# Two model blocks: gated linear attention, sparse attention, recurrence, attention, feed-forward

A Trainium2 kernel in Tile, and a series of changes to it. Each change is traced through the code, then its result is given.

The kernel keeps the activations `x` feature-major in SBUF and streams most weight matrices as units through the class `Stream`. Each unit is loaded into a `wraw` tile and split by the ScalarE and VectorE into a high part `whi` and a low part `wlo`, and `mm3` multiplies with three matmuls per block. `W.get()` hands units out strictly in packing order, traces the deferred PSUM evacuations with `flush`, and advances background generators by a fixed number of steps per unit. PSUM tiles come in tags "a" and "m" with four slots each; tag "m" serves the gate tiles `pg` and the accumulators of `acc4`. Reads and writes are ordered by dependencies recorded in the order in which the Python code traces them, so a read traced before its producer sees the older contents.

## The inputs

The reference program's inputs, by name, type and shape:

~~~text
x: float32 [1, 256, 1024]
meta: float32 [16, 1024]
norm_mix: float32 [2, 1024]
norm_ffn: float32 [2, 1024]
norm_final: float32 [1024]
gla_w_in: float32 [1, 1024, 3072]
gla_w_a1: float32 [1, 1024, 16]
gla_w_a2: float32 [1, 16, 512]
gla_b_a: float32 [1, 512]
gla_g_out: float32 [1, 1024]
gla_w_out: float32 [1, 1024, 1024]
dsa_w_in: float32 [1, 1024, 1864]
dsa_g_kv: float32 [1, 256]
dsa_w_uk: float32 [1, 8, 256, 128]
dsa_w_uv: float32 [1, 8, 256, 128]
dsa_w_out: float32 [1, 1024, 1024]
rel_bias: float32 [32, 8]
ffn_w_in: float32 [2, 1024, 5632]
ffn_w_out: float32 [2, 2816, 1024]
a_norm_2: float32 [1, 1024]
a_w_in_2: float32 [1, 1024, 2048]
a_conv_w_2: float32 [1, 4, 1024]
a_conv_b_2: float32 [1, 1024]
a_w_gate_2: float32 [1, 8, 128, 256]
a_b_gate_2: float32 [1, 8, 256]
a_lambda_2: float32 [1, 1024]
a_w_out_2: float32 [1, 1024, 1024]
kv_norm_2: float32 [1024]
w_kv_2: float32 [1024, 2048]
k_norm_2: float32 [64]
b_norm_2: float32 [1, 1024]
b_w_q_2: float32 [1, 1024, 1024]
b_q_norm_2: float32 [1, 64]
b_rel_bias_2: float32 [1, 16, 192]
b_w_o_2: float32 [1, 1024, 1024]
mlp_norm_2: float32 [2, 1024]
w_up_2: float32 [2, 1024, 4096]
w_down_2: float32 [2, 4096, 1024]
~~~

## The kernel

This version passes the check below. Parts that the changes do not touch are left out, as marked.

~~~python
import math
from contextlib import ExitStack
import numpy as np
import concourse.bass as bass
import concourse.tile as tile
from concourse import mybir
from concourse._compat import with_exitstack
F32 = mybir.dt.float32
F32R = mybir.dt.float32r
AF = mybir.ActivationFunctionType
OP = mybir.AluOpType
AX = mybir.AxisListType
PSUM = bass.MemoryType.PSUM
DRAM = bass.MemoryType.DRAM
D = 1024
KT = D // 128
NM = 16
S = 256
T = NM + S
EPS = 1e-6
TOK = ((0, 16), (16, 144), (144, 272))
NFF = 22
NEG = -1.0e30
OUT_KEY = -3.0e38
TAKEN = -3.4e38
NREL1 = T + S - 1
NREL2 = 2 * S - 1
CST = {}
# ... lines 29 to 39 left out
CST_W = _c
class Stream:
    RING = 7
# ... lines 43 to 58 left out
    def load_to(self, g):
        while self.nd <= min(g, len(self.groups) - 1):
            i = self.nd
            off, w = self.goff[i]
            raw = self.raw_pool.tile([128, 1024], F32, name="wraw")
# ... lines 64 to 67 left out
    def hi_to(self, j):
        while self.nh <= min(j, len(self.units) - 1):
            i = self.nh
            w = self.units[i]
            g, c = self.where[i]
            self.load_to(g)
            raw = self.raws[g][:, c:c + w]
            hi = self.hi_pool.tile([128, 1024], F32R, name="whi")
            self.nc.scalar.activation(hi[:, :w], raw, AF.Copy)
            self.parts[i] = (hi, None)
            self.nh += 1
    def lo_to(self, j):
        while self.nl <= min(j, len(self.units) - 1):
            i = self.nl
            self.hi_to(i)
            w = self.units[i]
            g, c = self.where[i]
            raw, hi = self.raws[g][:, c:c + w], self.parts[i][0]
            lo = self.lo_pool.tile([128, 1024], F32R, name="wlo")
            self.nc.vector.tensor_tensor(lo[:, :w], raw, f32(hi[:, :w]), op=OP.subtract)
            self.parts[i] = (hi, lo)
            self.nl += 1
            if i + 1 == len(self.units) or self.where[i + 1][0] != g:
                del self.raws[g]
                self.load_to(g + self.raw_bufs)
    def get(self, n=1):
        p = self.pos
        self.lo_to(p + n - 1)
        self.flush()
        top = min(self.RING - 1, n + 4)
        self.hi_to(p + top)
        self.lo_to(p + top - 1)
        self.pos += n
        for b in list(self.back):
            for _ in range(b[1] * n):
                if next(b[0], self) is self:
                    self.back.remove(b)
                    break
        r = [self.parts.pop(i) for i in range(p, p + n)]
        return r[0] if n == 1 else r
    def defer(self, fn, *args):
        self.late.append((fn, args))
    def background(self, gen, rate=1):
        self.back.append((gen, rate))
    def drain(self):
        for gen, _ in self.back:
            for _ in gen:
                pass
        self.back = []
    def flush(self):
        late, self.late = self.late, []
        for fn, args in late:
            fn(*args)
def f32(ap):
    return ap.bitcast(F32)
@with_exitstack
def two_blocks_kernel(ctx: ExitStack, tc, w_flat, units, groups, cst_d, h_d, b_rel_d, wg_d, out_d, upto=None):
    nc = tc.nc
    act, dve, pool, pe = nc.scalar, nc.vector, nc.gpsimd, nc.tensor
    consts = ctx.enter_context(tc.tile_pool(name="consts", bufs=1))
    raw_p = ctx.enter_context(tc.tile_pool(name="wraw", bufs=4))
    hi_p = ctx.enter_context(tc.tile_pool(name="whi", bufs=Stream.RING))
    lo_p = ctx.enter_context(tc.tile_pool(name="wlo", bufs=Stream.RING))
    xp = ctx.enter_context(tc.tile_pool(name="xp", bufs=2))
    sm = ctx.enter_context(tc.tile_pool(name="sm", bufs=2))
    psp = ctx.enter_context(tc.tile_pool(name="psp", bufs=4, space=PSUM))
    drp = ctx.enter_context(tc.tile_pool(name="drp", bufs=1, space=DRAM))
    ctx.enter_context(tc.manual_schedule())
    def ps(tag="a"):
        return psp.tile([128, 512], F32, name="ps_" + tag, tag=tag)
    def mm3(out, wh, wl, ah, al, start, stop):
        pe.matmul(out, wh, ah, start=start, stop=False, skip_group_check=True)
        pe.matmul(out, wh, al, start=False, stop=False, skip_group_check=True)
        pe.matmul(out, wl, ah, start=False, stop=stop, skip_group_check=True)
    def two(ap):
        return ap.rearrange("p (a b) -> p a b", a=2)
    W = Stream(nc, w_flat, units, groups, raw_p, hi_p, lo_p)
    x = consts.tile([128, KT, T], F32, name="x")
    keep, gla_w, rel_w = CST["wa1"][0], CST["rel_bias"][0], CST_W
    cst = consts.tile([128, keep], F32, name="cst")
# ... lines 148 to 153 left out
    W.load_to(3)
    def C(name, a=0, b=None, base=0, src=None):
        o, w = CST[name]
        o -= base
        return (cst if src is None else src)[:, o + a:o + (w if b is None else b)]
    ident, rev = C("ident"), C("rev")
    ones = consts.tile([128, 128], F32, name="ones")
    pool.memset(ones, 1.0)
    epsc = consts.tile([128, 1], F32, name="epsc")
    pool.memset(epsc, EPS)
    one_col = ones[:, 0:1]
    gfa = consts.tile([128, 8], F32, name="gfa")
    gf2 = consts.tile([128, 8], F32, name="gf2")
    def split(h, lo, src):
        act.activation(h, src, AF.Copy)
        dve.tensor_tensor(lo, src, f32(h), op=OP.subtract)
    class Norm:
        def __init__(self, n, gain):
            self.n, self.c0, self.gain = n, T - n, gain
            self.xh = xp.tile([128, KT, T], F32R, name="xh")
            self.xl = xp.tile([128, KT, T], F32R, name="xl")
            self.ssq = sm.tile([128, T], F32, name="ssq")
        def ops(self, k):
            return self.xh[:, k, :self.n], self.xl[:, k, :self.n]
        def parts(self, k0, nk=1):
            for k in range(k0, k0 + nk):
                g = self.gain[:, k:k + 1]
                xk = x[:, k, self.c0:]
                h, lo = self.ops(k)
                act.activation(h, xk, AF.Copy, scale=g)
                dve.scalar_tensor_tensor(lo, xk, g, f32(h), op0=OP.mult, op1=OP.subtract)
        def squares(self, k0, nk=1):
            for k in range(k0, k0 + nk):
                self.square(k, self.ssq)
        def feed(self, k0, nk=1):
            self.parts(k0, nk)
            if k0:
                self.squares(self.done, k0 - self.done)
            self.done = k0
            if k0 + nk == KT:
                self.squares(k0, nk)
        def square(self, k, ssq, **scale):
            n, c0 = self.n, self.c0
            if k == 0:
                act.activation(ssq[:, :n], x[:, k, c0:], AF.Square, **scale)
            else:
                sq = sm.tile([128, T], F32, name="sq", bufs=3)
                act.activation(sq[:, :n], x[:, k, c0:], AF.Square, **scale)
                pool.tensor_tensor(ssq[:, :n], ssq[:, :n], sq[:, :n], op=OP.add)
        def total(self, ssq):
            p = ps("m")
            pe.matmul(p[:, :self.n], ones, ssq[:, :self.n], start=True, stop=True)
            return p
        def finish(self):
            n = self.n
            p = self.total(self.ssq)
            sd = sm.tile([128, T], F32, name="sd", bufs=1)
            self.s = sm.tile([128, T], F32, name="sB")
            act.activation(sd[:, :n], p[:, :n], AF.Sqrt, bias=epsc, scale=1.0 / D)
            dve.reciprocal(self.s[:, :n], sd[:, :n])
            return self.s
        def s2(self):
            return self.s[:, None, :self.n].to_broadcast([128, 2, self.n])
    class Given:
        def __init__(self, yh, yl, n):
            self.yh, self.yl, self.n = yh, yl, n
        def ops(self, k):
            return self.yh[:, k, :self.n], self.yl[:, k, :self.n]
    def unit_mm(nm, hl, out, ks=range(KT), m=128, st=True, c0=0):
        for k in ks:
            h, lo = nm.ops(k)
            mm3(out, hl[0][:, m * k:m * k + m], hl[1][:, m * k:m * k + m], h[:, c0:], lo[:, c0:],
                k == 0 and st, k == KT - 1)
    def group4(nm, outs, mid=None, after=1):
        hls = W.get(4)
        for i, ks in enumerate(((0, 1, 2, 3), (4, 5), (6, 7))):
            for hl, (out, m, st, c0) in zip(hls, outs):
                unit_mm(nm, hl, out, ks, m, st, c0)
            if i == after and mid is not None:
                mid()
    def wide4():
        pp = [ps() for _ in range(4)]
        return pp, [(p[:, :T], 128, True, 0) for p in pp]
    def narrow4():
        pp = [ps() for _ in range(2)]
        return pp, [(pp[j // 2][:, 256 * (j % 2):256 * (j % 2) + 256], 128, j % 2 == 0, 0) for j in range(4)]
    def narrow2(nm, c0=0):
        p = ps()
        for j in range(2):
            unit_mm(nm, W.get(), p[:, 256 * j:256 * j + 256], c0=c0)
        return p
    def mid_out():
        W.flush()
        nc.sync.dma_start(out_d, x[:, :, NM:])
    def acc4():
        return [two(ps("m")) for _ in range(4)]
    def rows_unit(acc, hl, h, lo, first):
        for n in range(8):
            sl = slice(128 * n, 128 * n + 128)
            mm3(acc[n // 2][:, n % 2], hl[0][:, sl], hl[1][:, sl], h, lo, first and n % 2 == 0, False)
    def rows_last(acc, ops, done):
        hls = W.get(2)
        for n2 in range(4):
            for n in (2 * n2, 2 * n2 + 1):
                for i, (hl, (h, lo)) in enumerate(zip(hls, ops)):
                    sl = slice(128 * n, 128 * n + 128)
                    mm3(acc[n2][:, n % 2], hl[0][:, sl], hl[1][:, sl], h, lo, False, i == 1)
            done(n2)
    def residual_pair(acc, n2, nxt):
        xk = x[:, 2 * n2:2 * n2 + 2, NM:]
        dve.tensor_tensor(xk, xk, acc[n2], op=OP.add)
        if nxt is not None:
            nxt.feed(2 * n2, 2)
        else:
            nc.sync.dma_start(out_d[:, 2 * n2:2 * n2 + 2], xk)
    def residual_tile(k, p, nxt):
        xk = x[:, k, T - nxt.n:]
        dve.tensor_tensor(xk, xk, p[:, :nxt.n], op=OP.add)
        nxt.feed(k)
# ... lines 273 to 278 left out
    for k in range(1, KT):
        sq0 = sm.tile([128, T], F32, name="sq", bufs=3)
# ... lines 281 to 284 left out
    c1 = consts.tile([128, 8], F32, name="c1")
    elam = consts.tile([128, 8], F32, name="elam")
    c1n = consts.tile([128, 8], F32, name="c1n")
    def decay_rate():
        lam, z = C("lam"), elam
        w = consts.tile([128, 8], F32, name="lw")
        w2 = consts.tile([128, 8], F32, name="lw2")
        p = consts.tile([128, 8], F32, name="lp")
# ... lines 293 to 317 left out
    rel_s = drp.tile([8, NREL1 + 1], F32, name="rel_s")
    rel_m = drp.tile([128, 8, NREL1 + 1], F32, name="rel_m")
    def gla():
        with tc.tile_pool(name="gla", bufs=1) as ar:
            gc = ar.tile([128, gla_w - keep], F32, name="gc")
            act.dma_start(gc, cst_d[:, keep:gla_w])
            rc = ar.tile([32, rel_w - gla_w], F32, name="rc", tag="S", bufs=2)
            act.dma_start(rc, cst_d[:32, gla_w:])
            kT = ar.tile([128, 4, T], F32, name="kT")
            qT = ar.tile([128, 4, T], F32, name="qT")
            ktok = ar.tile([128, 3, 512], F32, name="ktok")
            vtok = ar.tile([128, 3, 1024], F32, name="vtok")
            sr = ar.tile([128, KT, T], F32, name="sr")
            lad = ar.tile([128, 2, 3, 512], F32, name="lad", tag="g12")
            la, dec = lad[:, 0], lad[:, 1]
            dect = ar.tile([128, 4, 6], F32, name="dect")
            a1 = ar.tile([33, T], F32, name="a1")
            def G(name):
                return C(name, base=keep, src=gc)
            pool.memset(a1[0:32], 0.0)
            pool.memset(a1[32:33], 1.0)
            yh = xp.tile([128, KT, T], F32R, name="xh")
            yl = xp.tile([128, KT, T], F32R, name="xl")
            wa1h = ar.tile([128, 128], F32R, name="wa1h")
            wa1l = ar.tile([128, 128], F32R, name="wa1l")
            split(wa1h, wa1l, G("wa1"))
            def low_rank():
                pa = ps("m")
                for k in range(KT):
                    h, lo = n0.ops(k)
                    mm3(pa[:16, :T], wa1h[:, 16 * k:16 * k + 16], wa1l[:, 16 * k:16 * k + 16], h, lo,
                        k == 0, k == KT - 1)
                dve.tensor_tensor(a1[0:16], pa[:16, :T], n0.s[0:16], op=OP.mult)
# ... lines 351 to 365 left out
            def suffix(t):
                a, b = TOK[t]
                m = b - a
                pD = ps("m")
                pe.matmul(pD[:m], G("later")[:m, :m], la[:m, t], start=True, stop=True)
                act.activation(dec[:m, t], pD[:m], AF.Exp)
            def totals():
                pt = ps("m")
                for t, (a, b) in enumerate(TOK):
                    for h in range(4):
                        pe.matmul(pt[:, 6 * h + 2 * t:6 * h + 2 * t + 2], la[:b - a, t, 128 * h:128 * h + 128],
                                  G("chunk")[:b - a], start=True, stop=True)
                act.activation(dect.rearrange("p a b -> p (a b)"), pt[:, :24], AF.Exp)
            def k_tok(t):
                a, b = TOK[t]
                m = b - a
                p = ps("m")
                for h in range(4):
                    pe.transpose(p[:m, 128 * h:128 * h + 128], kT[:, h, a:b], ident)
                dve.tensor_tensor(ktok[:m, t], p[:m], dec[:m, t], op=OP.mult)
            def rel_table():
                tab = ar.tile([8, NREL1 + 1], F32, name="rel_tab", tag="S", bufs=2)
# ... lines 388 to 396 left out
            def v_unit(i):
                p = ps()
                unit_mm(n0, W.get(), p[:, :T])
                def evac():
                    vts[i] = ar.tile([128, T], F32, name="vT", bufs=4)
                    dve.tensor_tensor(vts[i], p[:, :T], n0.s, op=OP.mult)
                W.defer(evac)
# ... lines 404 to 414 left out
            def q_unit(i):
                p = ps()
                unit_mm(n0, W.get(), p[:, :T])
                W.defer(lambda: dve.scalar_tensor_tensor(qT[:, i], p[:, :T], 128.0 ** -0.5, n0.s,
                                                         op0=OP.mult, op1=OP.mult))
            def r_unit(i):
                p = ps()
                unit_mm(n0, W.get(), p[:, :T])
                def evac():
                    r = sm.tile([128, T], F32, name="rs", bufs=3)
                    dve.tensor_tensor(r, p[:, :T], n0.s, op=OP.mult)
                    act.activation(sr[:, i], r, AF.Silu)
                W.defer(evac)
            CH = [(0, 0, 16, 0), (1, 0, 64, 2), (1, 64, 64, 3), (2, 0, 64, 4), (2, 64, 64, 5)]
            SS = {}
            def states(h):
                s = ar.tile([128, 5, 256], F32, name="S", bufs=2)
# ... lines 432 to 445 left out
            ssq = sm.tile([128, 4, 3], F32, name="ssq43", bufs=1)
            rso = sm.tile([128, 4, 3], F32, name="rso", bufs=1)
            pool.memset(ssq, 1.0)
            def outputs(h):
# ... lines 450 to 460 left out
                for t, (a, b) in enumerate(TOK):
                    m = b - a
                    scr = sm.tile([128, T], F32, name="rs", bufs=3)
                    act.activation(scr[:m, :256], on[:m, t, cs], AF.Square, accum_out=ssq[:m, h, t:t + 1])
            def norms(h0):
                sd = sm.tile([128, 2, 3], F32, name="sd4")
                act.activation(sd, ssq[:, h0:h0 + 2], AF.Sqrt, bias=epsc, scale=1.0 / 256)
                dve.reciprocal(rso[:, h0:h0 + 2], sd)
                for h in (h0, h0 + 1):
                    for t, (a, b) in enumerate(TOK):
                        o = on[:b - a, t, 256 * h:256 * h + 256]
                        dve.tensor_scalar(o, o, rso[:b - a, h, t:t + 1], None, op0=OP.mult)
            def y_tiles(h):
                ks = (2 * h, 2 * h + 1)
                ys = []
                for k in ks:
# ... lines 477 to 479 left out
                    y = sm.tile([128, T], F32, name="rs", bufs=3)
# ... lines 481 to 504 left out
            for i in range(1, 8):
# ... lines 506 to 509 left out
                if i % 2 == 0:
                    v_tok(h)
                    if h >= 1:
                        if on is None:
                            on = ar.tile([128, 3, 1024], F32, name="on", tag="g12")
# ... lines 515 to 551 left out
    def gated(ar, nm, n, pg, pu, hh, hl_):
        t1 = ar.tile([128, T], F32, name="t1", bufs=2)
        sg = ar.tile([128, T], F32, name="sg", bufs=2)
        dve.tensor_tensor(t1[:, :n], pg, nm.s[:, :n], op=OP.mult)
        act.activation(sg[:, :n], t1[:, :n], AF.Silu)
        def rest():
            u = ar.tile([128, T], F32, name="u", bufs=2)
            dve.tensor_tensor(u[:, :n], pu, nm.s[:, :n], op=OP.mult)
            dve.tensor_tensor(u[:, :n], u[:, :n], sg[:, :n], op=OP.mult)
            split(hh, hl_, u[:, :n])
        W.defer(rest)
    def ffn_wide(nm, nxt_gain):
        with tc.tile_pool(name="ffn1", bufs=1) as ar:
            hh = ar.tile([128, NFF, T], F32R, name="hh")
            hl_ = ar.tile([128, NFF, T], F32R, name="hl")
# ... lines 567 to 590 left out
    def softmax_rows(ar, lg, spans):
        mx = sm.tile([128, 2], F32, name="mx", bufs=3)
        den = sm.tile([128, 2], F32, name="den", bufs=3)
        rd = sm.tile([128, 2], F32, name="rd", bufs=3)
# ... lines 595 to 602 left out
    def dsa():
        nm = n2
        QT = ((0, 0, 144), (1, 144, 272))
        with tc.tile_pool(name="dsa", bufs=1) as ar:
            bias = ar.tile([128, 8, 416], F32, name="bias")
            rm = rel_m[:]
            L = NREL1 + 1
# ... lines 610 to 612 left out
            kd = ar.tile([128, T], F32, name="kd")
            wt = ar.tile([128, S], F32, name="wt")
            wtok = ar.tile([128, 2, 8], F32, name="wtok")
            craw = ar.tile([128, 2, T], F32, name="craw")
            cn = ar.tile([128, 2, T], F32, name="cn")
            ch = ar.tile([128, 2, T], F32R, name="ch")
            cl = ar.tile([128, 2, T], F32R, name="cl")
            qi = ar.tile([128, 4, S], F32, name="qi")
            qT = ar.tile([128, 8, S], F32, name="qT")
            kT = ar.tile([128, 8, T], F32, name="kT")
            vt = ar.tile([128, 3, 1024], F32, name="vt")
            sc = ar.tile([128, 416], F32, name="sc")
            cs = sm.tile([128, T], F32, name="ssq")
# ... lines 626 to 630 left out
            def evac_first():
                dve.tensor_tensor(kd[0:64], pk[:64, :T], sB[0:64], op=OP.mult)
                dve.tensor_tensor(wt[64:72], pk[64:72, NM:T], sB[64:72, NM:], op=OP.mult)
                dve.tensor_tensor(qi[:, 0:2], two(pq0), sB2, op=OP.mult)
# ... lines 635 to 641 left out
            def evac_c():
                for j in range(2):
                    dve.tensor_tensor(craw[:, j], pc[j][:, :T], sB, op=OP.mult)
                act.activation(cn, craw, AF.Square)
                pool.tensor_tensor(cs, cn[:, 0], cn[:, 1], op=OP.add)
            W.defer(evac_c)
            def q_pair(i):
                p = narrow2(nm, c0=NM)
                W.defer(lambda: dve.tensor_tensor(qT[:, 2 * i:2 * i + 2], two(p), sB2, op=OP.mult))
# ... lines 651 to 658 left out
            def latents():
                pn = ps("m")
                pe.matmul(pn[:, :T], ones, cs, start=True, stop=True)
                csd = sm.tile([128, T], F32, name="sd", bufs=1)
                cr = sm.tile([128, T], F32, name="cr", bufs=1)
# ... lines 664 to 669 left out
            def score(h):
# ... lines 671 to 675 left out
                rl = ar.tile([128, 416], F32, name="lg", bufs=3)
# ... lines 677 to 683 left out
            def topk():
                dve.memset(sc[0:64, 80:144], OUT_KEY)
                dve.memset(sc[0:64, 144 + 208:416], OUT_KEY)
                for r in range(8):
                    ms = [sm.tile([128, 8], F32, name="m8", bufs=4) for _ in QT]
# ... lines 689 to 726 left out
            yh = xp.tile([128, KT, T], F32R, name="xh")
            yl = xp.tile([128, KT, T], F32R, name="xl")
# ... lines 729 to 731 left out
            def logits(h):
                p = ps()
                for t, o, n in QT:
                    pe.matmul(p[:, o:o + n], qT[:, h, 128 * t:128 * t + 128], kT[:, h, :n], start=True, stop=True)
                lg = ar.tile([128, 416], F32, name="lg", bufs=3)
                dve.scalar_tensor_tensor(lg, p[:, :416], scale, bias[:, h], op0=OP.mult, op1=OP.add)
                softmax_rows(ar, lg, QT)
                st[h] = lg
            def trans(h):
# ... lines 741 to 747 left out
                pt = ar.tile([128, 384], F32, name="pt", bufs=2)
                pm = ar.tile([16, 256], F32, name="pm", bufs=2)
# ... lines 750 to 752 left out
            def av(h):
                pt, pm, p = st.pop(h)
                sl = slice(128 * h, 128 * h + 128)
                for o, v, m, st_ in ((p[:, 0:256], vt[:16, 0, sl], pm, True), (p[:, 0:256], vt[:, 1, sl], pt[:, 0:256], False),
                                     (p[:, 128:256], vt[:, 2, sl], pt[:, 256:384], False)):
                    pe.matmul(o, v, m, start=st_, stop=not st_, skip_group_check=True)
                split(yh[:, h, :S], yl[:, h, :S], p[:, :256])
            W.flush()
            values(0)
            W.drain()
            logits(0)
            values(1)
# ... lines 765 to 774 left out
            nxt = Norm(S, C("n_ffn1"))
            rows_last(acc, [yy.ops(6), yy.ops(7)], lambda n2: residual_pair(acc, n2, nxt))
            return nxt
    n3 = dsa()
    if upto == "dsa":
        return mid_out()
    def ffn_narrow(nm, nxt):
        with tc.tile_pool(name="ffn2", bufs=1) as ar:
            hid = {}
            def pair(f, pg, pu):
                h = ar.tile([128, S], F32R, name="hh", bufs=4)
                lo = ar.tile([128, S], F32R, name="hl", bufs=4)
                W.defer(gated, ar, nm, S, pg, pu, h, lo)
                hid[f] = h, lo
            pp, outs = narrow4()
# ... lines 790 to 792 left out
            acc = acc4()
            W.background(decay_rate())
            for f in range(2, NFF):
                p = narrow2(nm)
                W.flush()
                rows_unit(acc, W.get(), *hid.pop(f - 2), f == 2)
                pair(f, p[:, :S], p[:, S:])
            W.flush()
            W.flush()
            rows_last(acc, [hid.pop(NFF - 2), hid.pop(NFF - 1)], lambda n2: residual_pair(acc, n2, nxt))
    def mlp(nm, nxt, name):
        with tc.tile_pool(name=name, bufs=1) as ar:
            hid = {}
            def pair(i, p):
                t = ar.tile([128, 2, S], F32, name="t", bufs=2)
                h = ar.tile([128, 2, S], F32, name="h", bufs=2)
                hh = ar.tile([128, 2, S], F32R, name="hh", bufs=3)
                hl_ = ar.tile([128, 2, S], F32R, name="hl", bufs=3)
                dve.tensor_tensor(t, two(p), nm.s2(), op=OP.mult)
                dve.scalar_tensor_tensor(h, t, 0.0, t, op0=OP.max, op1=OP.mult)
                split(hh, hl_, h)
                for j in range(2):
                    hid[2 * i + j] = hh[:, j], hl_[:, j]
            pp, outs = narrow4()
            group4(nm, outs, mid=nm.finish)
            for i in range(2):
                W.defer(pair, i, pp[i])
            acc = acc4()
            for i in range(2, 16):
                p = narrow2(nm)
                W.defer(pair, i, p)
                for j in range(2):
                    hl = W.get()
                    rows_unit(acc, hl, *hid.pop(2 * i - 4 + j), i == 2 and j == 0)
            for j in range(28, 30):
                hl = W.get()
                rows_unit(acc, hl, *hid.pop(j), False)
            rows_last(acc, [hid.pop(30), hid.pop(31)], lambda n2: residual_pair(acc, n2, nxt))
    class FinalNorm(Norm):
        def __init__(self):
            Norm.__init__(self, S, gfa)
            self.ssq2 = sm.tile([128, T], F32, name="ssq2", bufs=1)
        def squares(self, k0, nk=1):
            n, c0 = self.n, self.c0
            for k in range(k0, k0 + nk):
                g = gf2[:, k:k + 1]
                sq = self.ssq if k == 0 else sm.tile([128, T], F32, name="sq", bufs=3)
                act.activation(sq[:, :n], x[:, k, c0:], AF.Square)
                if k == 0:
                    dve.tensor_scalar(self.ssq2[:, :n], sq[:, :n], g, None, op0=OP.mult)
                else:
                    dve.scalar_tensor_tensor(self.ssq2[:, :n], sq[:, :n], g, self.ssq2[:, :n],
                                             op0=OP.mult, op1=OP.add)
                    pool.tensor_tensor(self.ssq[:, :n], self.ssq[:, :n], sq[:, :n], op=OP.add)
        def finish(self):
            s = Norm.finish(self)
# ... lines 849 to 851 left out
            t = sm.tile([128, T], F32, name="sd", bufs=1)
# ... lines 853 to 855 left out
            r = sm.tile([128, T], F32, name="cr", bufs=1)
            dve.reciprocal(r[:, :n], t[:, :n])
            self.s = sm.tile([128, T], F32, name="s12", bufs=1)
# ... lines 859 to 864 left out
    def lru():
        nm = n4
        with tc.tile_pool(name="lru", bufs=1) as ar:
            xr = ar.tile([128, 8, S], F32, name="xr")
            rg = ar.tile([128, 8, S], F32, name="rg")
            ix = ar.tile([128, 8, S], F32, name="ix")
            th = ar.tile([128, 8, S], F32, name="th")
            gg = ar.tile([128, 8, S], F32, name="gg")
            wg = ar.tile([128, 2048], F32, name="wg")
            nc.sync.dma_start(wg, wg_d)
            yh = xp.tile([128, KT, T], F32R, name="xh")
            yl = xp.tile([128, KT, T], F32R, name="xl")
            yy = Given(yh, yl, S)
            rs, pg, ready = {}, {}, set()
            def rec_evac(i, p):
                r = rs[i] = ar.tile([128, 2, S + 4], F32, name="rp", bufs=4)
                pool.memset(r[:, :, 0:3], 0.0)
                dve.tensor_tensor(r[:, :, 3:3 + S], two(p), nm.s2(), op=OP.mult)
                for j in range(2):
                    n = 2 * i + j
                    act.activation(xr[:, n], r[:, j, 0:S], AF.Identity, bias=C("conv_b", n, n + 1),
                                   scale=C("conv_w", n, n + 1))
            def taps(g, t):
                for n in range(4 * g, 4 * g + 4):
                    dve.scalar_tensor_tensor(xr[:, n], rs[n // 2][:, n % 2, t:t + S],
                                             C("conv_w", 8 * t + n, 8 * t + n + 1), xr[:, n],
                                             op0=OP.mult, op1=OP.add)
            def gates(g):
                while g not in ready:
                    next(work)
                for n in range(4 * g, 4 * g + 4):
                    pg[n] = ps("m")
                    for e in range(2):
                        pe.matmul(pg[n][:, 256 * e:256 * e + 256],
                                  wg[:, 256 * n + 128 * e:256 * n + 128 * e + 128], xr[:, n],
                                  start=True, stop=True)
            def sigmoids(n):
                act.activation(rg[:, n], pg[n][:, :S], AF.Sigmoid, bias=C("b_gate", 2 * n, 2 * n + 1))
                act.activation(ix[:, n], pg[n][:, S:], AF.Sigmoid, bias=C("b_gate", 2 * n + 1, 2 * n + 2))
                act.activation(th[:, n], rg[:, n], AF.Tanh, scale=c1n[:, n:n + 1])
                if n % 2:
                    pool.tensor_tensor(ix[:, n - 1:n + 1], ix[:, n - 1:n + 1], xr[:, n - 1:n + 1], op=OP.mult)
            def decays(n):
                a = rg[:, n:n + 2]
                for m in (n, n + 1):
                    act.activation(rg[:, m], rg[:, m], AF.Exp, scale=c1[:, m:m + 1])
                pool.tensor_tensor(xr[:, n:n + 2], a, a, op=OP.mult)
                dve.scalar_tensor_tensor(th[:, n:n + 2], xr[:, n:n + 2], 1.0, th[:, n:n + 2],
                                         op0=OP.add, op1=OP.mult)
            def scans(n):
                act.activation(th[:, n:n + 2], th[:, n:n + 2], AF.Sqrt)
                dve.tensor_tensor(ix[:, n:n + 2], th[:, n:n + 2], ix[:, n:n + 2], op=OP.mult)
                for m in (n, n + 1):
                    dve.tensor_tensor_scan(xr[:, m], rg[:, m], ix[:, m], 0.0, op0=OP.mult, op1=OP.add)
            def y_pair(n):
                gx = gg[:, n:n + 2]
                act.activation(gx, gx, AF.Gelu_apprx_tanh)
                dve.tensor_tensor(gx, gx, xr[:, n:n + 2], op=OP.mult)
                split(yh[:, n:n + 2, :S], yl[:, n:n + 2, :S], gx)
            def gate_pair(i):
                p = narrow2(nm)
                W.defer(lambda: dve.tensor_tensor(gg[:, 2 * i:2 * i + 2], two(p), nm.s2(), op=OP.mult))
            def rec_pair(i):
                p = narrow2(nm)
                W.defer(rec_evac, i, p)
            def renorm():
                for k in range(KT):
                    xk = x[:, k, NM:]
                    pool.tensor_scalar(xk, xk, C("n_final", k, k + 1), None, op0=OP.mult)
                    pool.tensor_tensor(xk, xk, nm.s1[:, :S], op=OP.mult)
                    yield
            def chain():
                for g in range(2):
                    for t in range(1, 4):
                        taps(g, t)
                        if t == 3:
                            ready.add(g)
                        yield
                    while 4 * g not in pg:
                        yield
                    for n in range(4 * g, 4 * g + 4):
                        sigmoids(n)
                        if n % 2:
                            yield
                for n in range(0, 8, 2):
                    decays(n)
                    yield
                for n in range(0, 8, 2):
                    scans(n)
                    yield
                for n in range(0, 8, 2):
                    y_pair(n)
                    yield
            pp, outs = narrow4()
            group4(nm, outs, mid=nm.finish)
            for i in range(2):
                W.defer(rec_evac, i, pp[i])
            W.background(renorm())
            work = chain()
            W.flush()
            W.background(work, 2)
            rec_pair(2)
            rec_pair(3)
            gates(0)
            gate_pair(0)
            gate_pair(1)
            gates(1)
            gate_pair(2)
            gate_pair(3)
            W.flush()
            W.drain()
            acc = acc4()
            for k in range(6):
                rows_unit(acc, W.get(), *yy.ops(k), k == 0)
            nxt = Norm(S, C("mlp0"))
            rows_last(acc, [yy.ops(6), yy.ops(7)], lambda n2: residual_pair(acc, n2, nxt))
            return nxt
    n5 = lru()
    if upto == "lru":
        return mid_out()
    n6 = Norm(S, C("kv_norm"))
# ... lines 986 to 988 left out
    def attention():
        with tc.tile_pool(name="att", bufs=1) as ar:
            biases = {}
            def bias_load(g):
                b = ar.tile([128, 4, 384], F32, name="bias2", bufs=3)
# ... lines 994 to 1003 left out
            qh = xp.tile([128, KT, T], F32R, name="xh")
            ql = xp.tile([128, KT, T], F32R, name="xl")
            kT = ar.tile([128, 8, S], F32, name="kT")
            qT = ar.tile([128, 8, S], F32, name="qT")
            vt = ar.tile([128, 2, 1024], F32, name="vt")
            sT = ar.tile([128, 2, 2], F32, name="sT")
            def q_operand(k):
                g = C("b_norm", k, k + 1)
                act.activation(qh[:, k, :S], x[:, k, NM:], AF.Copy, scale=g)
                dve.scalar_tensor_tensor(ql[:, k, :S], x[:, k, NM:], g, f32(qh[:, k, :S]),
                                         op0=OP.mult, op1=OP.subtract)
            def factors():
# ... lines 1016 to 1021 left out
                dve.reciprocal(s, s)
            def proj(xh, xl, between=None):
                pp = [ps("m"), ps("m")]
                for c in range(4):
                    wh, wl = W.get()
                    if between is not None:
                        between(c)
                    for t in range(2):
# ... lines 1030 to 1038 left out
            def head_norm(pp, i):
                for t in range(2):
                    a = ar.tile([128, 8, 64], F32, name="pa", bufs=2)
                    act.activation(a.rearrange("p a b -> p (a b)"), pp[t], AF.Copy, scale=sT[:, t, 0:1])
                    sq = ar.tile([128, 8, 64], F32, name="psq", bufs=1)
                    pool.tensor_tensor(sq, a, a, op=OP.mult)
                    ss = sm.tile([128, 8], F32, name="ss8")
                    dve.tensor_reduce(ss, sq, axis=AX.X, op=OP.add)
                    act.activation(ss, ss, AF.Sqrt, bias=epsc, scale=1.0 / 64)
                    rs = sm.tile([128, 8], F32, name="rs8")
                    dve.reciprocal(rs, ss)
                    an = ar.tile([128, 8, 64], F32, name="an", bufs=4)
                    dve.tensor_tensor(an, a, rs[:, :, None].to_broadcast([128, 8, 64]), op=OP.mult)
                    toks[i, t] = an.rearrange("p a b -> p (a b)")
            def to_feature(i, dst, gain, perm):
# ... lines 1054 to 1062 left out
            QT = ((0, 0, 128), (1, 128, 256))
            st = {}
            def logits(h):
# ... lines 1066 to 1070 left out
                lg = ar.tile([128, 384], F32, name="lg", bufs=3)
                dve.scalar_tensor_tensor(lg, p[:, :384], 0.125, biases[h // 4][:, h % 4], op0=OP.mult, op1=OP.add)
                softmax_rows(ar, lg, QT)
                st[h] = lg
                if h % 4 == 3 and h // 4 + 3 < 4:
                    bias_load(h // 4 + 3)
            def trans(h):
# ... lines 1078 to 1081 left out
                pt = ar.tile([128, 384], F32, name="pt", bufs=8)
# ... lines 1083 to 1094 left out
            def k_between(c):
                if c == 3:
                    factors()
            def q_operands():
                for k in range(KT):
                    q_operand(k)
                    yield
            W.defer(head_norm, proj(n6.xh, n6.xl, k_between), 0)
            W.background(q_operands(), 2)
            W.defer(head_norm, proj(n6.xh, n6.xl), 1)
            W.drain()
            pq = proj(qh, ql)
            to_feature(0, kT, C("k_norm"), ident)
            to_feature(1, kT, C("k_norm"), ident)
            W.defer(head_norm, pq, 0)
            W.defer(head_norm, proj(qh, ql), 1)
            step = [0]
            def heads(c):
# ... lines 1113 to 1120 left out
            def v_evac(pv, n):
                for t in range(2):
                    act.activation(vt[:, t, 512 * n:512 * n + 512], pv[t], AF.Copy, scale=sT[:, t, 0:1])
            W.defer(v_evac, proj(n6.xh, n6.xl, heads), 0)
            W.defer(v_evac, proj(n6.xh, n6.xl, heads), 1)
            yh = xp.tile([128, KT, T], F32R, name="xh")
            yl = xp.tile([128, KT, T], F32R, name="xl")
            yy = Given(yh, yl, S)
            W.flush()
            acc = acc4()
            done = 0
# ... lines 1132 to 1143 left out
            nxt = Norm(S, C("mlp1"))
            rows_last(acc, [yy.ops(6), yy.ops(7)], lambda n2: residual_pair(acc, n2, nxt))
            return nxt
    n7 = attention()
    if upto == "att":
        return mid_out()
    mlp(n7, None, "mlp2")
def _blk(w):
    k, n = w.shape
    return np.ascontiguousarray(w.reshape(k // 128, 128, n).transpose(1, 0, 2)).reshape(128, -1)
def _cols(w):
    return [_blk(w[:, 128 * i:128 * i + 128]) for i in range(w.shape[1] // 128)]
def _rows(w):
    return [_blk(w[128 * i:128 * i + 128]) for i in range(w.shape[0] // 128)]
def _fused(ups, downs, per, lag):
    n = len(downs)
    out = list(ups[:per * lag])
    for i in range(lag, n):
        out += ups[per * i:per * i + per]
        out.append(downs[i - lag])
    return out + downs[n - lag:]
def _pack(a):
# ... lines 1166 to 1169 left out
    def gate_up(w):
        return [b for f in range(NFF) for b in (_blk(w[:, 128 * f:128 * f + 128]),
                                                _blk(w[:, dff + 128 * f:dff + 128 * f + 128]))]
# ... lines 1173 to 1179 left out
    u += _cols(w[:, 1280:1792]) + _cols(w[:, 1024:1280]) + _cols(w[:, 0:1024])
    w = a["dsa_w_uk"][0].reshape(2, 4, 2, 128, 128)
    u += [np.ascontiguousarray(w[g].transpose(2, 1, 0, 3)).reshape(128, 1024) for g in range(2)]
    w = a["dsa_w_uv"][0].reshape(2, 4, 2, 128, 128)
    u += [np.ascontiguousarray(w[g].transpose(2, 1, 0, 3)).reshape(128, 1024) for g in range(2)]
    u += _rows(a["dsa_w_out"][0])
    u += _fused(gate_up(a["ffn_w_in"][1]), _rows(a["ffn_w_out"][1]), 2, 2)
    w = a["a_w_in_2"][0]
    rec, gate = _cols(w[:, 1024:]), _cols(w[:, :1024])
    u += rec + gate
    u += _rows(a["a_w_out_2"][0])
    def mlp(w_up, w_down):
        up, down = _cols(w_up), _rows(w_down)
        out = up[:4]
        for i in range(2, 16):
            out += up[2 * i:2 * i + 2] + down[2 * i - 4:2 * i - 2]
        return out + down[28:]
# ... lines 1197 to 1204 left out
def _groups(units):
    return [1] * len(units)
def _rel_buckets():
    import jax.numpy as jnp
# ... lines 1209 to 1215 left out
    large = jnp.minimum(large, nb - 1)
    return np.asarray(ret + jnp.where(n < max_exact, n, large))
def _constants(a):
    c = np.zeros((128, CST_W), np.float32)
    def put(name, v):
        o, w = CST[name]
        c[:v.shape[0], o:o + v.shape[1]] = v
    col = lambda v: np.asarray(v).reshape(-1, 128).T
    put("n_mix0", col(a["norm_mix"][0]))
    put("n_mix1", col(a["norm_mix"][1]))
# ... lines 1226 to 1235 left out
    put("k_norm", col(np.tile(a["k_norm_2"], 2)))
    put("q_norm", col(np.tile(a["b_q_norm_2"][0], 2)))
    put("conv_w", col(a["a_conv_w_2"][0].reshape(-1)))
    put("conv_b", col(a["a_conv_b_2"][0]))
    put("b_gate", col(a["a_b_gate_2"][0].reshape(-1)))
    put("lam", col(a["a_lambda_2"][0]))
    put("ident", np.eye(128, dtype=np.float32))
    put("rev", np.eye(128, dtype=np.float32)[::-1])
    s = np.arange(128)
    put("later", np.where((s[:, None] > s[None, :]) & (s[:, None] // 64 == s[None, :] // 64),
                          1.0 / 16, 0.0).astype(np.float32))
    put("chunk", np.where(s[:, None] // 64 == np.arange(2)[None, :], 1.0 / 16, 0.0).astype(np.float32))
    put("wa1", _blk(a["gla_w_a1"][0]))
    put("wa2b", np.concatenate([a["gla_w_a2"][0], np.zeros((16, 512), np.float32),
                                a["gla_b_a"][0][None]], 0))
    put("rel_bias", a["rel_bias"])
    put("onehot", (np.arange(32)[:, None] == _rel_buckets()[None, :]).astype(np.float32))
    return c
def layout(inputs):
    a = {k: np.asarray(v) for k, v in inputs.items()}
    units = _pack(a)
    groups = _groups(units)
    loads, u = [], 0
    for n in groups:
        loads.append(np.concatenate(units[u:u + n], 1).reshape(-1))
        u += n
    flat = np.concatenate(loads)
    h = np.concatenate([a["meta"], a["x"][0]], 0)
    h = np.ascontiguousarray(h.T.reshape(KT, 128, T).transpose(1, 0, 2))
    d = np.arange(NREL2 + 1) - (S - 1)
    rel = np.ascontiguousarray(a["b_rel_bias_2"][0][:, np.clip(-d, -63, 128) + 63])
    arrays = {"in_w_dram": flat, "in_cst_dram": _constants(a), "in_h_dram": h, "in_rel_dram": rel,
              "in_gate_dram": np.ascontiguousarray(a["a_w_gate_2"][0].transpose(1, 0, 2)).reshape(128, 2048)}
    return arrays, ([v.shape[1] for v in units], groups)
def build(nc, arrays, plan, upto=None):
    aps = {n: nc.dram_tensor(n, v.shape, mybir.dt.from_np(v.dtype), kind="ExternalInput").ap()
           for n, v in arrays.items()}
    out = nc.dram_tensor("out_0_dram", (128, KT, S), F32, kind="ExternalOutput").ap()
    with tile.TileContext(nc) as tc:
        two_blocks_kernel(tc, aps["in_w_dram"], *plan, aps["in_cst_dram"], aps["in_h_dram"],
                          aps["in_rel_dram"], aps["in_gate_dram"], out, upto)
def kernel(**inputs):
    import concourse.bacc as _bacc
    from concourse.bass_utils import run_bass_kernel_spmd as _run
    arrays, plan = layout(inputs)
    nc = _bacc.Bacc("TRN2", target_bir_lowering=False, num_devices=1)
    build(nc, arrays, plan)
    r = _run(nc, [arrays], core_ids=[0])
    y = np.asarray(r.results[0]["out_0_dram"])
    return np.ascontiguousarray(y.transpose(2, 1, 0).reshape(1, S, D))
~~~

## The check

Each version is built for the chip and then run in the instruction-level simulator with its race detector on. The run must end, and the outputs must be finite and agree with the reference within bounds. A version can fail by a data race (a PSUM bank conflict among them), a semaphore race, a deadlock, NaN or inf, wrong values, a read of memory that it has not written, or a refusal by the build. The simulator fills memory that was never written with NaN and refuses most reads of bytes that still belong to an earlier tile. Tile gives a tile its slot at its first write; tiles of one tag take their slots in the order in which the code first writes them, while other ready work may be reordered; a deadlock over slots is found when the kernel is built.

## Change 1, to the kernel above

~~~diff
--- before.py
+++ after.py
@@ -890,8 +890,6 @@
                                              C("conv_w", 8 * t + n, 8 * t + n + 1), xr[:, n],
                                              op0=OP.mult, op1=OP.add)
             def gates(g):
-                while g not in ready:
-                    next(work)
                 for n in range(4 * g, 4 * g + 4):
                     pg[n] = ps("m")
                     for e in range(2):
@@ -937,8 +935,6 @@
                 for g in range(2):
                     for t in range(1, 4):
                         taps(g, t)
-                        if t == 3:
-                            ready.add(g)
                         yield
                     while 4 * g not in pg:
                         yield
@@ -962,7 +958,7 @@
             W.background(renorm())
             work = chain()
             W.flush()
-            W.background(work, 2)
+            W.background(work)
             rec_pair(2)
             rec_pair(3)
             gates(0)
~~~

The change removes the loop in `gates` that advances `work` until `ready` holds the group, drops the `ready.add(g)` in `chain`, and lowers the background rate of `work` from two to one. Two things are to be checked: whether `sigmoids(0)` to `sigmoids(3)` are traced before `gates(1)` writes new `pg` tiles of tag "m", and whether `taps(g, 3)` is traced before the matmuls of `gates(g)` read `xr`.

`rec_pair(2)`, `rec_pair(3)`, `gate_pair(0)` and `gate_pair(1)` each call `narrow2`, which calls `W.get()` twice. Eight calls therefore stand between `W.background(work)` and `gates(1)`, and at rate one each takes `chain` one `yield` further. Steps 1 to 3 trace `taps(0, 1)` to `taps(0, 3)`. Step 4 yields in `while 4 * g not in pg`. Step 5 traces `sigmoids(0)` and `sigmoids(1)`, step 6 `sigmoids(2)` and `sigmoids(3)`. All readers of the first four `pg` tiles precede the next four.

For the convolution, group 0 is complete at step 3, before `gates(0)`. Steps 7 and 8 trace `taps(1, 1)` and `taps(1, 2)`; `taps(1, 3)` is step 9, inside the first `get` of `gate_pair(2)`. `gates(1)` no longer advances `work`, so its matmuls on `xr[:, 4]` to `xr[:, 7]` are traced after step 8, and step 9 writes `xr` behind those reads.

The gate logits of channel tiles 4 to 7 lack the fourth convolution term. Every byte read has been written, so the fault appears only as wrong values.

Verdict: it gives wrong values.

Result: the version gave wrong values.

~~~text
output 0 (1, 256, 1024): relative error 3.677e-01 (under 2e-2 is asked for); farthest at (0, 170, 816): 9.00356674194336 for -5.60330057144165
~~~

## Change 2, to the kernel above

~~~diff
--- before.py
+++ after.py
@@ -95,14 +95,14 @@
         self.lo_to(p + n - 1)
         self.flush()
         top = min(self.RING - 1, n + 4)
-        self.hi_to(p + top)
-        self.lo_to(p + top - 1)
         self.pos += n
         for b in list(self.back):
             for _ in range(b[1] * n):
                 if next(b[0], self) is self:
                     self.back.remove(b)
                     break
+        self.hi_to(p + top)
+        self.lo_to(p + top - 1)
         r = [self.parts.pop(i) for i in range(p, p + n)]
         return r[0] if n == 1 else r
     def defer(self, fn, *args):
@@ -889,9 +889,13 @@
                     dve.scalar_tensor_tensor(xr[:, n], rs[n // 2][:, n % 2, t:t + S],
                                              C("conv_w", 8 * t + n, 8 * t + n + 1), xr[:, n],
                                              op0=OP.mult, op1=OP.add)
+            def need(what):
+                while what not in ready:
+                    for w in work:
+                        next(w, None)
             def gates(g):
-                while g not in ready:
-                    next(work)
+                need(("conv", g))
+                ready.add(("gates", g))
                 for n in range(4 * g, 4 * g + 4):
                     pg[n] = ps("m")
                     for e in range(2):
@@ -923,7 +927,10 @@
                 split(yh[:, n:n + 2, :S], yl[:, n:n + 2, :S], gx)
             def gate_pair(i):
                 p = narrow2(nm)
-                W.defer(lambda: dve.tensor_tensor(gg[:, 2 * i:2 * i + 2], two(p), nm.s2(), op=OP.mult))
+                def evac():
+                    dve.tensor_tensor(gg[:, 2 * i:2 * i + 2], two(p), nm.s2(), op=OP.mult)
+                    ready.add(("gg", i))
+                W.defer(evac)
             def rec_pair(i):
                 p = narrow2(nm)
                 W.defer(rec_evac, i, p)
@@ -933,38 +940,46 @@
                     pool.tensor_scalar(xk, xk, C("n_final", k, k + 1), None, op0=OP.mult)
                     pool.tensor_tensor(xk, xk, nm.s1[:, :S], op=OP.mult)
                     yield
-            def chain():
-                for g in range(2):
-                    for t in range(1, 4):
-                        taps(g, t)
-                        if t == 3:
-                            ready.add(g)
-                        yield
-                    while 4 * g not in pg:
-                        yield
-                    for n in range(4 * g, 4 * g + 4):
-                        sigmoids(n)
-                        if n % 2:
-                            yield
-                for n in range(0, 8, 2):
+            def until(what):
+                while what not in ready:
+                    yield
+            def chain(g):
+                ns = range(4 * g, 4 * g + 4, 2)
+                for t in range(1, 4):
+                    taps(g, t)
+                    if t == 3:
+                        ready.add(("conv", g))
+                    yield
+                yield from until(("gates", g))
+                if g == 1:
+                    yield from until(("y", 1))
+                for n in ns:
+                    sigmoids(n)
+                    sigmoids(n + 1)
+                    yield
+                for n in ns:
                     decays(n)
                     yield
-                for n in range(0, 8, 2):
+                for n in ns:
                     scans(n)
                     yield
-                for n in range(0, 8, 2):
+                for n in ns:
+                    yield from until(("gg", n // 2))
                     y_pair(n)
+                    ready.add(("y", n // 2))
                     yield
             pp, outs = narrow4()
             group4(nm, outs, mid=nm.finish)
             for i in range(2):
                 W.defer(rec_evac, i, pp[i])
             W.background(renorm())
-            work = chain()
             W.flush()
-            W.background(work, 2)
+            work = [chain(0), chain(1)]
+            W.background(work[0])
             rec_pair(2)
             rec_pair(3)
+            W.flush()
+            W.background(work[1])
             gates(0)
             gate_pair(0)
             gate_pair(1)
@@ -972,10 +987,12 @@
             gate_pair(2)
             gate_pair(3)
             W.flush()
-            W.drain()
             acc = acc4()
             for k in range(6):
+                need(("y", k // 2))
                 rows_unit(acc, W.get(), *yy.ops(k), k == 0)
+            need(("y", 3))
+            W.drain()
             nxt = Norm(S, C("mlp0"))
             rows_last(acc, [yy.ops(6), yy.ops(7)], lambda n2: residual_pair(acc, n2, nxt))
             return nxt
~~~

The change moves the look-ahead in `get` after the background steps, splits `chain` into one generator per group at rate one, and replaces the drain before `acc4` with `need` calls. Two things are to be checked: whether `sigmoids(4)` to `sigmoids(7)` are traced before `rows_unit` first writes the `acc` tiles of tag "m", and whether each `y_pair` follows its `gg` evacuation and precedes the matmuls reading `yh` and `yl`.

`W.get()` calls 1 to 4 trace `taps(0, 1)` to `taps(0, 3)` and one idle step. Calls 5 to 12, in the four `gate_pair`s, take `chain(0)` through its sigmoids, `decays`, `scans`, `y_pair(0)` in call 11 and `y_pair(2)` in call 12. `chain(1)` traces its taps in calls 5 to 7, before `gates(1)`, idles in call 8 on ("gates", 1), then waits for ("y", 1). It stands behind `chain(0)` in `self.back`, so call 12 also traces `sigmoids(4)` and `sigmoids(5)`, and call 13 traces the other two. Call 13 is the argument `W.get()` of the first `rows_unit`, evaluated before its matmuls, so all four readers precede the first write to `acc`.

The evacuations of `gg[:, 0:2]`, `gg[:, 2:4]` and `gg[:, 4:6]` are flushed in calls 7, 9 and 11; that of `gg[:, 6:8]` by the `W.flush()` before `acc4`. Each sets ("gg", i), and `until` holds `y_pair` for it. `need(("y", k // 2))` at k = 4 steps `chain(1)` through `scans(6)` and `y_pair(4)`; call 17 traces `y_pair(6)`. `need(("y", 3))` stands before `rows_last`, so every `yh` and `yl` read follows its writer.

Verdict: it passes the check.

Result: the version passed the check.

## Change 3, to the kernel above

~~~diff
--- before.py
+++ after.py
@@ -95,8 +95,6 @@
         self.lo_to(p + n - 1)
         self.flush()
         top = min(self.RING - 1, n + 4)
-        self.hi_to(p + top)
-        self.lo_to(p + top - 1)
         self.pos += n
         for b in list(self.back):
             for _ in range(b[1] * n):
~~~

The change deletes the two look-ahead calls in `get`, so `get` splits weight units into `whi` and `wlo` only when they are requested. Two things are to be checked: whether `lo_to(p + n - 1)` alone fills `self.parts` for every unit that `get` pops, and whether `load_to(g + self.raw_bufs)` writes a `wraw` slot only after all readers of its earlier tile have been traced.

`get` still begins with `self.lo_to(p + n - 1)`. Its loop runs while `self.nl` is at most that index, and each trip calls `self.hi_to(i)`, which stores `(hi, None)`, then traces the subtract and stores `(hi, lo)`. Units p to p + n - 1 therefore all hold a full pair when `self.parts.pop(i)` takes them. The largest request printed is `W.get(4)`, and `whi` and `wlo` have `Stream.RING` = 7 slots, so a new tile takes the slot of a unit seven places earlier, whose matmuls were traced after an earlier `get`.

`_groups` returns ones, so group g is one unit. The readers of its `wraw` tile are the Copy in `hi_to` and the subtract in `lo_to`. The line `self.load_to(g + self.raw_bufs)` stands after both. With `raw_bufs` the depth of that pool, `bufs=4`, the load takes the slot of group g itself. The Copy of unit g + 1 is now traced after this load, but it reads another slot. Weight values, their order and all deferred work are unchanged.

Verdict: it passes the check.

Result: the version passed the check.

## Change 4, to the kernel above

~~~diff
--- before.py
+++ after.py
@@ -95,14 +95,14 @@
         self.lo_to(p + n - 1)
         self.flush()
         top = min(self.RING - 1, n + 4)
-        self.hi_to(p + top)
-        self.lo_to(p + top - 1)
         self.pos += n
         for b in list(self.back):
             for _ in range(b[1] * n):
                 if next(b[0], self) is self:
                     self.back.remove(b)
                     break
+        self.hi_to(p + top)
+        self.lo_to(p + top - 1)
         r = [self.parts.pop(i) for i in range(p, p + n)]
         return r[0] if n == 1 else r
     def defer(self, fn, *args):
@@ -889,9 +889,11 @@
                     dve.scalar_tensor_tensor(xr[:, n], rs[n // 2][:, n % 2, t:t + S],
                                              C("conv_w", 8 * t + n, 8 * t + n + 1), xr[:, n],
                                              op0=OP.mult, op1=OP.add)
+            def need(what):
+                while what not in ready:
+                    next(work)
             def gates(g):
-                while g not in ready:
-                    next(work)
+                need(g)
                 for n in range(4 * g, 4 * g + 4):
                     pg[n] = ps("m")
                     for e in range(2):
@@ -946,15 +948,16 @@
                         sigmoids(n)
                         if n % 2:
                             yield
-                for n in range(0, 8, 2):
-                    decays(n)
-                    yield
-                for n in range(0, 8, 2):
-                    scans(n)
-                    yield
-                for n in range(0, 8, 2):
-                    y_pair(n)
-                    yield
+                    for n in range(4 * g, 4 * g + 4, 2):
+                        decays(n)
+                        yield
+                    for n in range(4 * g, 4 * g + 4, 2):
+                        scans(n)
+                        yield
+                    for n in range(4 * g, 4 * g + 4, 2):
+                        y_pair(n)
+                        ready.add(("y", n // 2))
+                        yield
             pp, outs = narrow4()
             group4(nm, outs, mid=nm.finish)
             for i in range(2):
@@ -972,10 +975,12 @@
             gate_pair(2)
             gate_pair(3)
             W.flush()
-            W.drain()
             acc = acc4()
             for k in range(6):
+                need(("y", k // 2))
                 rows_unit(acc, W.get(), *yy.ops(k), k == 0)
+            need(("y", 3))
+            W.drain()
             nxt = Norm(S, C("mlp0"))
             rows_last(acc, [yy.ops(6), yy.ops(7)], lambda n2: residual_pair(acc, n2, nxt))
             return nxt
~~~

The change moves the look-ahead in `get` after the background steps, runs `decays`, `scans` and `y_pair` per group inside `chain`, and moves the drain behind the first six `rows_unit` calls. Two things are to be checked: whether the deferred evacuation in `gate_pair` writes `gg[:, n:n + 2]` before `y_pair(n)` reads it, and whether `sigmoids(4)` to `sigmoids(7)` are traced before `rows_unit` writes `acc`.

`gate_pair(i)` defers its write of `gg[:, 2 * i:2 * i + 2]` after both `get` calls of its `narrow2`, so the next `flush` traces it. `work` still runs at rate two. Calls 1 to 4, in the `rec_pair`s, finish the taps of group 0 and then idle. After `gates(0)`, call 5 traces `sigmoids(0)` to `sigmoids(3)` and call 6 `decays(0)` and `decays(2)`. Call 7 flushes the write of `gg[:, 0:2]` and traces both `scans`. Call 8, the second of `gate_pair(1)`, traces `y_pair(0)` and `y_pair(2)`.

`y_pair(2)` applies Gelu to `gg[:, 2:4]`, but the write of those columns is deferred only after call 8 returns. The tile has its slot from the first evacuation, and these bytes still belong to an earlier tile, so the read is refused. `need` guards the matmuls of `gates` and the readers of `yh` and `yl`, but no read of `gg`. On a chip the Gelu of leftover bytes would enter `yh`, so the harm is real.

`y_pair(6)` repeats the fault in call 12. The other place holds: call 9 traces `sigmoids(4)` to `sigmoids(7)`, and `rows_unit` first writes `acc` after call 13.

Verdict: it reads memory that it has not written, or goes out of bounds.

Result: the version read memory that it had not written, or went out of bounds.

~~~text
RuntimeError: Attempt to read data for sbuf tensor gg_7587 (id: 1005) accessed memory that's potentially conflicting with
  - qT_3949 (line 621, id: 503)
  - kT_3950 (line 622, id: 504)
~~~

## Change 5, to the kernel above

~~~diff
--- before.py
+++ after.py
@@ -962,7 +962,7 @@
             W.background(renorm())
             work = chain()
             W.flush()
-            W.background(work, 2)
+            W.background(work)
             rec_pair(2)
             rec_pair(3)
             gates(0)
~~~

The change lowers the rate at which `get` advances the `lru` generator `work` from two steps per unit to one. Two things are to be checked: whether `taps(1, 3)` is traced before the matmuls of `gates(1)` read `xr`, and whether `sigmoids(0)` to `sigmoids(3)` are traced before `gates(1)` writes new `pg` tiles of tag "m".

Eight `W.get()` calls, two per `narrow2`, stand between `W.background(work)` and `gates(1)`, and each now takes one step. Steps 1 to 3 trace the taps of group 0, step 4 idles, steps 5 and 6 trace `sigmoids(0)` to `sigmoids(3)`, and steps 7 and 8 trace `taps(1, 1)` and `taps(1, 2)`. At `gates(1)` the set `ready` holds only 0, so `next(work)` runs once: it traces `taps(1, 3)`, executes `ready.add(1)` and yields. The matmuls on `xr[:, 4]` to `xr[:, 7]` follow all three taps. `taps(1, ...)` finds its inputs, as `rec_evac(2)` and `rec_evac(3)` are flushed in calls 3 and 5.

`pg[0]` to `pg[3]` fill the four "m" slots. Their readers are steps 5 and 6, before `gates(1)` writes the next four; `gate_pair` takes its tiles from tag "a".

Calls 9 and 10 trace `sigmoids(4)` to `sigmoids(7)`, calls 11 and 12 `decays(0)` and `decays(2)`. `W.flush()` then writes the last `gg` columns, and `W.drain()` traces the remaining `decays`, the `scans` and every `y_pair` before `acc4`.

Verdict: it passes the check.

Result: the version passed the check.
